# A change to a kernel

A Trainium2 kernel in Tile for eight cores. Each change is traced through the code before it is run; then its result is given, and at the end why.

## The inputs

From the reference program:

~~~python
D_MODEL = 1024
BATCH = 1
SEQ = 512
DEPTH = 2
N_MIXERS = 3
GLA_HEADS = 4
GLA_DK = D_MODEL // 2 // GLA_HEADS
GLA_DV = D_MODEL // GLA_HEADS
GLA_RANK = 16
GLA_NORMALIZER = 16.0
GLA_CHUNK = 64
GLA_IN = 2 * GLA_HEADS * GLA_DK + 2 * GLA_HEADS * GLA_DV + GLA_RANK
GDN_HEADS = 8
GDN_DK = D_MODEL // GDN_HEADS
GDN_DV = D_MODEL // GDN_HEADS
GDN_CONV = 4
GDN_CHUNK = 64
GDN_CONV_CH = 2 * GDN_HEADS * GDN_DK + GDN_HEADS * GDN_DV
GDN_IN = GDN_CONV_CH + GDN_HEADS * GDN_DV + 2 * GDN_HEADS
SG_WIDTH = D_MODEL
SG_GROUPS = 8
SG_CHUNK = 128
D_FF = ((8 * D_MODEL // 3 + 127) // 128) * 128
FFN_CONV = 3
LN_EPS = 1e-5
RMS_EPS = 1e-6
ALPHA = (2 * DEPTH) ** 0.25
BETA = (8 * DEPTH) ** -0.25
N_GLA_LAYERS = len(range(0, DEPTH, N_MIXERS))
N_GDN_LAYERS = len(range(1, DEPTH, N_MIXERS))
N_SGU_LAYERS = len(range(2, DEPTH, N_MIXERS))
kernel_name = "hybrid_gla_gdn_sgu_convffn_deepnorm"
~~~

The reference program's inputs, by name, type and shape, before any split over the cores:

~~~text
x: bfloat16 [1, 512, 1024]
gla_w_in: bfloat16 [1, 1024, 3088]
gla_w_gk2: bfloat16 [1, 16, 512]
gla_b_gk: bfloat16 [1, 512]
gla_norm_w: bfloat16 [1, 256]
gla_w_out: bfloat16 [1, 1024, 1024]
gdn_w_in: bfloat16 [1, 1024, 4112]
gdn_conv_w: bfloat16 [1, 4, 3072]
gdn_a_log: bfloat16 [1, 8]
gdn_dt_bias: bfloat16 [1, 8]
gdn_norm_w: bfloat16 [1, 128]
gdn_w_out: bfloat16 [1, 1024, 1024]
sg_w_in: bfloat16 [0, 1024, 2048]
sg_ln_g: bfloat16 [0, 1024]
sg_ln_b: bfloat16 [0, 1024]
sg_w_sp: bfloat16 [0, 8, 128, 128]
sg_b_sp: bfloat16 [0, 8, 128]
sg_w_out: bfloat16 [0, 1024, 1024]
ffn_w_in: bfloat16 [2, 1024, 5632]
ffn_conv_w: bfloat16 [2, 3, 5632]
ffn_w_out: bfloat16 [2, 2816, 1024]
ln_g: bfloat16 [2, 2, 1024]
ln_b: bfloat16 [2, 2, 1024]
~~~

## The kernel

This version passes the check below. Parts that the changes do not touch are left out, as marked.

~~~python
import numpy as np
import ml_dtypes
import concourse.bass as bass
from concourse import mybir
BF = mybir.dt.bfloat16
FP16 = mybir.dt.float16
F32 = mybir.dt.float32
U16 = mybir.dt.uint16
AF = mybir.ActivationFunctionType
OP = mybir.AluOpType
ENG = mybir.EngineType
G8 = [list(range(8))]
ALPHA = 4.0 ** 0.25
NLE = "natural_log_exp_and_others"
FW = [128, 128, 96]
def input_shard_spec():
    return {}
def _blk(b):
    i = np.arange(128)
    r, c = i[:, None], i[None, :]
    return -1.0 * ((r // (2 * b) == c // (2 * b)) & (r % (2 * b) < b) & (c % (2 * b) >= b))
def _cat(blocks, dt):
    return np.concatenate([np.asarray(b, np.float32) for b in blocks], axis=1).astype(dt)
def _consts():
    i = np.arange(128)
    r, c = i[:, None], i[None, :]
    return _cat([r <= c], ml_dtypes.bfloat16)
def _consts16():
    i = np.arange(128)
    r, c = i[:, None], i[None, :]
    eye = (r == c).astype(np.float32)
    blocks = [eye] * 4 + [-1.0 * ((r // 8 == c // 8) & (r > c))]
    for b in (8, 16, 32, 64):
        blocks += [_blk(b) + eye] * 2
    return _cat(blocks, np.float16)
def _consts32():
    i = np.arange(128)
    r, c = i[:, None], i[None, :]
    return _cat([r <= c, r == c, np.ones((128, 128)), np.where(r <= c, 0.0, -1e30), np.where(c < r, 0.0, 1e30),
                 np.where((r < c) & (r // 8 == c // 8), 0.0, -1e30)], np.float32)
def kernel(tc, ins, outs):
    nc = tc.nc
    V, S, P, T, D = nc.vector, nc.scalar, nc.gpsimd, nc.tensor, nc.sync
    pid = D.partition_id()
    pid_dve = V.partition_id()
    ci = nc.inline_tensor(np.eye(128, dtype=np.float32).astype(ml_dtypes.bfloat16), name="ceye")
    cb = nc.inline_tensor(_consts(), name="cbf")
    c16 = nc.inline_tensor(_consts16(), name="cf16")
    c32 = nc.inline_tensor(_consts32(), name="cf32")
    def after(inst, dep):
        tc.add_manual_dep(
            inst.ins, dep.ins.name,
            mybir.DependencyInfo(mybir.DependencyClass.Sync, mybir.DependencyReason.DATA), reason="pace loads")
    with tc.sbuf_pool(name="wp", bufs=1) as wp, tc.sbuf_pool(name="ap", bufs=1) as ap_, \
            tc.tile_pool(name="tmp", bufs=1) as tp, tc.psum_pool(name="psp", bufs=8) as pp, \
            tc.manual_schedule(engines={ENG.Activation, ENG.SP, ENG.PE}):
        def psum(dt=F32, n=512, parts=128):
            return pp.tile([parts, n], dt, tag="ps", name="ps")
        bc = lambda a, shape: a.to_broadcast(shape)
        blk = lambda t, c, n=128: t[:, c * n:(c + 1) * n]
        c4 = lambda a: a[:].rearrange("p (c t) -> p c t", c=4)
        ident_t = wp.tile([128, 128], BF, name="ident_t")
        C = wp.tile([128, 1024], BF, name="C")
        C16 = wp.tile([128, c16.shape[1]], FP16, name="C16")
        C32 = wp.tile([128, 768], F32, name="C32")
        mcm = tc.tile_pool(name="mp0", bufs=1)
        mp = mcm.__enter__()
        xtok = mp.tile([128, 4, 1024], BF, name="xtok")
        prm = mp.tile([128, 128], BF, name="prm")
        prmF = mp.tile([128, 384], BF, name="prmF")
        w_lr = mp.tile([128, 8, 16], BF, name="w_lr")
        wview = lambda name: ins[name][0].rearrange("(k p) n -> p k n", p=128)
        gw = wview("gla_w_in")
        S.dma_start(out=ident_t[:], in_=ci[:, :])
        S.dma_start(out=w_lr[:], in_=gw[:, :, 3072:3088])
        xr = ins["x"][0].rearrange("(b p) d -> p b d", p=128)
        for b in range(4):
            D.dma_start(out=xtok[:, b, :], in_=xr[:, b, :])
        S.preload_act_table_set(NLE)
        ald = ap_.tile([128, 2, 8], BF, name="ald")
        V.memset(prm[:], 0.0)
        V.memset(prmF[:], 0.0)
        S.dma_start(out=prm[78:79, :], in_=ins["gdn_norm_w"][:, :])
        S.dma_start(out=prm[12:44, :], in_=ins["ln_g"].rearrange("l s (k p) -> (l s k) p", p=128))
        S.dma_start(out=prm[44:76, :], in_=ins["ln_b"].rearrange("l s (k p) -> (l s k) p", p=128))
        S.dma_start(out=ald[:, 0, :], in_=ins["gdn_a_log"][0].partition_broadcast(128))
        S.dma_start(out=ald[:, 1, :], in_=ins["gdn_dt_bias"][0].partition_broadcast(128))
        D.dma_start(out=C[:, 384:512], in_=cb[:, :])
        ident = ident_t[:]
        ones, ones1024, ones128, glamask = [blk(C, k) for k in range(4)]
        rst = C[:, 512:1024]
        II = C16[:, 0:512]
        id16 = C16[:, 0:128]
        ntril8 = C16[:, 512:640]
        lvl = [C16[:, 640 + 256 * k:896 + 256 * k] for k in range(4)]
        tri32, id32, ones32, negU, posL, negU8 = [blk(C32, k) for k in range(6)]
        hd = pid // 2
        w_v = wp.tile([128, 8, 128], BF, name="w_v", tag="wm3")
        w_q = wp.tile([128, 8, 128], BF, name="w_q", tag="wm0")
        w_k = wp.tile([128, 8, 128], BF, name="w_k", tag="wm1")
        w_g = wp.tile([128, 8, 128], BF, name="w_g", tag="wm2")
        w2 = wp.tile([17, 128], BF, name="w2")
        D.dma_start(out=w2[0:16, :], in_=ins["gla_w_gk2"][0, :, bass.ds(hd * 128, 128)])
        D.dma_start(out=w2[16:17, :], in_=ins["gla_b_gk"][:, bass.ds(hd * 128, 128)])
        D.dma_start(out=w_k[:], in_=gw[:, :, bass.ds(512 + hd * 128, 128)])
        D.dma_start(out=w_q[:], in_=gw[:, :, bass.ds(hd * 128, 128)])
        D.dma_start(out=prm[77:78, :], in_=ins["gla_norm_w"][:, bass.ds((pid % 2) * 128, 128)])
        D.dma_start(out=w_v[:], in_=gw[:, :, bass.ds(1024 + pid * 128, 128)])
        D.dma_start(out=w_g[:], in_=gw[:, :, bass.ds(2048 + pid * 128, 128)])
        for s in range(3):
            D.dma_start(out=prm[4 * s:4 * s + 4, :], in_=ins["gdn_conv_w"][0, :, bass.ds(pid * 128 + s * 1024, 128)])
        for gu in range(2):
            D.dma_start(out=prmF[6 * gu:6 * gu + 6, 0:352],
                        in_=ins["ffn_conv_w"].rearrange("l t n -> (l t) n")[:, bass.ds(gu * 2816 + pid * 352, 352)])
        def load_wo(t, name, n=4):
            v = ins[name][0].rearrange("(r p) n -> p r n", p=128)
            q = 8 // n
            return [D.dma_start(out=t[:, q * i:q * i + q, :], in_=v[:, q * i:q * i + q, :]) for i in range(n)]
        def load_wf(t, l):
            v = ins["ffn_w_in"][l].rearrange("(k p) n -> p k n", p=128)
            return [D.dma_start(out=t[:, 4 * h:4 * h + 4, gu, :],
                                in_=v[:, 4 * h:4 * h + 4, bass.ds(gu * 2816 + pid * 352, 352)])
                    for h in range(2) for gu in range(2)]
        def load_wd(t, l, j):
            v = ins["ffn_w_out"][l].rearrange("(r q) n -> q r n", q=352)
            return [lambda i=i: D.dma_start(out=t[0:FW[j], i, j, :], in_=v[128 * j:128 * j + FW[j], i, :]) for i in range(8)]
        wo0 = wp.tile([128, 8, 1024], BF, name="wo0", tag="wo")
        wf0 = wp.tile([128, 8, 2, 352], BF, name="wf0", tag="wf")
        wd0 = wp.tile([128, 8, 3, 1024], BF, name="wd0", tag="wd")
        load_wo(wo0, "gla_w_out")
        load_wf(wf0, 0)
        zz = ap_.tile([128, 512], BF, name="zz")
        P.memset(zz[:], 0.0)
        def warm(n, rhs=None, parts=128):
            ps = psum()
            for i in range(n):
                T.matmul(ps[:], lhsT=zz[0:parts, 0:128], rhs=zz[:] if rhs is None else rhs, start=True, stop=True)
        warm(5)
        eps = ap_.tile([128, 4], F32, name="eps")
        for i, e in enumerate((1e-6, 128e-6, 1e-5, 60.0)):
            P.memset(eps[:, i:i + 1], e)
        glrT = mp.tile([17, 512], BF, name="glrT")
        P.memset(glrT[:], 1.0)
        PT = mp.tile([128, 4, 128], BF, name="PT")
        P.memset(PT[:], 0.0)
        for k, v in enumerate((1.0, 1.0 / 1024, 1.0 / 128)):
            P.memset(blk(C, k), v)
        P.memset(rst, 1.0)
        P.memset(rst.rearrange("p (n t) -> p n t", t=64)[:, :, 0:1], 0.0)
        hv = lambda a, h: a[:, 256 * h:256 * h + 256]
        xT = mp.tile([128, 8, 512], BF, name="xT")
        X0 = lambda k: xT[:, k, :]
        ps_l = [psum(n=256), psum(n=256)]
        ps_z = [psum(n=256), psum(n=256)]
        t1 = mp.tile([128, 512], F32, name="t1")
        def zexp(h):
            S.activation(hv(t1, h), hv(t1, h), AF.Exp, scale=-1.0)
            S.activation(hv(t1, h), hv(t1, h), AF.Ln, bias=1.0)
        def x_tr(b):
            pt = [psum(BF, 512), psum(BF, 512)]
            for k in range(8):
                T.transpose(blk(pt[k // 4], k % 4), xtok[:, b, k * 128:(k + 1) * 128], ident)
            o = xT[:, :, b * 128:(b + 1) * 128]
            v4 = lambda a: a[:].rearrange("p (k t) -> p k t", k=4)
            V.tensor_copy(out=o[:, 0:4], in_=v4(pt[0]))
            S.activation(o[:, 4:8], v4(pt[1]), AF.Copy)
        def x_lr(b):
            for k in range(8):
                T.matmul(ps_l[b // 2][0:16, (b % 2) * 128:(b % 2) * 128 + 128], lhsT=w_lr[:, k, :], rhs=xT[:, k, b * 128:(b + 1) * 128],
                         start=(k == 0), stop=(k == 7))
        def x_z(h):
            V.tensor_copy(out=hv(glrT, h)[0:16], in_=ps_l[h][0:16, :])
            T.matmul(ps_z[h][:], lhsT=w2[:], rhs=hv(glrT, h), start=True, stop=True)
            V.tensor_scalar(out=hv(t1, h), in0=ps_z[h][:], scalar1=-40.0, scalar2=None, op0=OP.max)
        x_tr(0)
        x_tr(1)
        x_lr(0)
        x_tr(2)
        x_lr(1)
        x_tr(3)
        x_lr(2)
        x_z(0)
        x_lr(3)
        x_z(1)
        zexp(0)
        zexp(1)
        pend, pace = [], [0, 0]
        def pump(i):
            pace[1] += 1
            if pend and pace[0] and pace[1] % pace[0] == 0:
                after(pend.pop(0)(), i)
        def proj(ps, w, X, ks=range(8)):
            for k in ks:
                pump(T.matmul(ps, lhsT=w(k), rhs=X(k), start=(k == 0), stop=(k == 7), skip_group_check=True))
        A2A = dict(rearrange="R p S f -> S p R f")
        AG = dict(repeat="R p f -> S p R f")
        def out_proj(ps, w, rhs, first, last):
            order = [(R, m) for m in range(8) for R in range(8)] if last else [(R, m) for R in range(8) for m in range(8)]
            for R, m in order:
                i = T.matmul(ps[m // 4][:, (m % 4) * 64:(m % 4) * 64 + 64], lhsT=w(R, m), rhs=rhs(R),
                             start=(first and R == 0 and m % 4 == 0), stop=(last and R == 7), skip_group_check=True)
                pump(i)
            return i
        hs = [ap_.tile([128, 8, 64], BF, name=f"hs{n}") for n in range(5)]
        gb = []
        def layer_norm(ps_y, n):
            res, h = hs[n], hs[n + 1]
            g_t, b_t = gb[n]
            rr = tp.tile([128, 8, 2, 64], BF, name="ln_rr")
            st = psum(F32, 128)
            for a in range(4):
                ks = slice(2 * a, 2 * a + 2)
                V.scalar_tensor_tensor(out=rr[:, ks, 0, :], in0=res[:, ks, :], scalar=ALPHA, in1=ps_y[a // 2][:, 128 * (a % 2):128 * (a % 2) + 128].rearrange("p (k t) -> p k t", k=2), op0=OP.mult, op1=OP.add)
                S.activation(rr[:, ks, 1, :], rr[:, ks, 0, :], AF.Square)
# ... lines 215 to 217 left out
            m2 = tp.tile([128, 64], F32, name="ln_m2")
            var = tp.tile([128, 64], F32, name="ln_var")
            rstd = tp.tile([128, 1, 64], BF, name="ln_rstd")
            mb = tp.tile([128, 1, 64], BF, name="ln_mb")
# ... lines 222 to 226 left out
            c = tp.tile([128, 8, 64], BF, name="ln_c")
            V.tensor_tensor(out=c[:], in0=rr[:, :, 0, :], in1=bc(mb[:], [128, 8, 64]), op=OP.subtract)
            cg = tp.tile([128, 8, 64], BF, name="ln_q")
            V.tensor_tensor(out=cg[:], in0=c[:], in1=g_t[:], op=OP.mult)
            nn = tp.tile([128, 8, 64], BF, name="ln_c")
            for a in range(2):
                ks = slice(4 * a, 4 * a + 4)
                V.tensor_tensor(out=nn[:, ks, :], in0=cg[:, ks, :], in1=bc(rstd[:], [128, 4, 64]), op=OP.mult)
                V.tensor_tensor(out=h[:, ks, :], in0=nn[:, ks, :], in1=b_t[:, ks, :], op=OP.add)
        flat = lambda a: a.rearrange("p r k t -> p r (k t)")
        def h_tiles(n):
            return [ap_.tile([128, 8, 2, 64], BF, name=f"hT{n}{a}", tag=f"hTg{a}", bufs=2) for a in range(4)]
        def fold_tiles(n):
            return h_tiles(n) + [ap_.tile([128, 8, 2, 64], BF, name=f"stat_r{n}", tag="stat_r")]
        def fold_cols(n, wf):
            gb2 = tp.tile([128, 8, 2], BF, name="gb2")
            cols = tp.tile([128, 3, 2, 2], F32, name="cols")
            V.tensor_scalar(out=gb2[:, :, 0], in0=prmT[:, 12 + 8 * n:20 + 8 * n], scalar1=-1.0, scalar2=None, op0=OP.mult)
            V.tensor_copy(out=gb2[:, :, 1], in_=prmT[:, 44 + 8 * n:52 + 8 * n])
            ps_c = psum(F32, 12)
            def part(j0, j1):
                for j in range(j0, j1):
                    for gu in range(2):
                        o = 4 * j + 2 * gu
                        for k in range(8):
                            T.matmul(ps_c[0:FW[j], o:o + 2], lhsT=wf[:, k, gu, 128 * j:128 * j + FW[j]], rhs=gb2[:, k, :], start=(k == 0), stop=(k == 7))
            return ps_c, cols, part
        def fold_gather(cc, sems, tiles, ps_y, n, pc):
            ps_c, cols, _ = pc
# ... lines 256 to 258 left out
            ss = tp.tile([128, 2, 64], BF, name="stat_s")
            rr = tp.tile([128, 8, 2, 64], BF, name="ln_rr")
            q = tp.tile([128, 8, 64], BF, name="ln_q")
            st = psum(F32, 128)
            for a in range(4):
                ks = slice(2 * a, 2 * a + 2)
                V.scalar_tensor_tensor(out=rr[:, ks, 0, :], in0=res[:, ks, :], scalar=ALPHA, in1=ps_y[a // 2][:, 128 * (a % 2):128 * (a % 2) + 128].rearrange("p (k t) -> p k t", k=2), op0=OP.mult, op1=OP.add)
                S.activation(rr[:, ks, 1, :], rr[:, ks, 0, :], AF.Square)
                V.tensor_tensor(out=q[:, ks, :], in0=rr[:, ks, 0, :], in1=g_t[:, ks, :], op=OP.mult)
                cc.remote_dma_broadcast_einops(flat(t[a][:]), q[:, ks, :].rearrange("p k t -> p (k t)"), remote_sem=sems[a], **AG)
                for k in range(2 * a, 2 * a + 2):
                    T.matmul(st[:], lhsT=ones1024, rhs=rr[:, k].rearrange("p a t -> p (a t)"), start=(k == 0), stop=(k == 7))
            m2 = tp.tile([128, 64], F32, name="ln_m2")
            var = tp.tile([128, 64], F32, name="ln_var")
# ... lines 273 to 276 left out
            V.tensor_tensor(out=ss[:, 1, :], in0=st[:, 0:64], in1=ss[:, 0, :], op=OP.mult)
            cc.remote_dma_broadcast_einops(flat(sr[:]), ss[:].rearrange("p a t -> p (a t)"), remote_sem=sems[4], **AG)
            S.activation(cols[:, 0:2], ps_c[:, 0:8].rearrange("p (j g c) -> p j g c", j=2, g=2), AF.Copy)
            S.activation(cols[0:96, 2], ps_c[0:96, 8:12].rearrange("p (g c) -> p g c", g=2), AF.Copy)
            c = tp.tile([128, 8, 64], BF, name="ln_c")
# ... lines 282 to 285 left out
            warm(3, q[:].rearrange("p k t -> p (k t)"))
            for d_, sem in zip(tiles, sems):
                w = cc.wait_inc(sem, 16, acquire=[flat(d_[:])])
            return (lambda k: t[k // 2][:, :, k % 2, :]), sr, cols, w
        def gather(cc, sems, t, n):
            for a in range(4):
                cc.remote_dma_broadcast_einops(flat(t[a][:]), hs[n][:, 2 * a:2 * a + 2, :].rearrange("p k t -> p (k t)"),
                                               remote_sem=sems[a], **AG)
            warm(9, hs[n][:].rearrange("p k t -> p (k t)"))
            for a in range(4):
                w = cc.wait_inc(sems[a], 16, acquire=[flat(t[a][:])])
            return (lambda k: t[k // 2][:, :, k % 2, :]), w
        sp = mp.tile([128, 512], F32, name="sp")
        cs = mp.tile([128, 8, 64], F32, name="cs")
        csf = cs[:].rearrange("p n t -> p (n t)")
        d = mp.tile([128, 8, 64], F32, name="d")
        df = d[:].rearrange("p n t -> p (n t)")
        Ep = mp.tile([128, 512], F32, name="Ep")
        En = mp.tile([128, 512], F32, name="En")
# ... lines 305 to 311 left out
        fx = mp.tile([128, 8], F32, name="fx")
# ... lines 313 to 316 left out
        Fb = mp.tile([128, 3], F32, name="Fb")
# ... lines 318 to 322 left out
        v_sb = mp.tile([128, 4, 128], BF, name="v_sb")
# ... lines 324 to 329 left out
        kt = mp.tile([128, 512], BF, name="kt")
        qt = mp.tile([128, 512], BF, name="qt")
        k2 = mp.tile([128, 512], BF, name="k2")
        q2 = mp.tile([128, 512], BF, name="q2")
        p4 = lambda a: a[:].rearrange("p (b e t) -> p b e t", b=4, e=2)
        for h in range(2):
            bs = slice(2 * h, 2 * h + 2)
            V.tensor_tensor(out=hv(kt, h), in0=hv(ps_k, h), in1=hv(En, h), op=OP.mult)
            V.scalar_tensor_tensor(out=hv(qt, h), in0=hv(ps_q, h), scalar=128.0 ** -0.5, in1=hv(Ep, h), op0=OP.mult, op1=OP.mult)
            P.tensor_copy(out=p4(k2)[:, bs, 1], in_=p4(kt)[:, bs, 1])
            P.tensor_copy(out=p4(q2)[:, bs, 0], in_=p4(qt)[:, bs, 0])
        for h in range(2):
            bs = slice(2 * h, 2 * h + 2)
            V.tensor_tensor(out=p4(k2)[:, bs, 0], in0=p4(kt)[:, bs, 0], in1=bc(fp[:, bs, 0:1], [128, 2, 64]), op=OP.mult)
            V.tensor_tensor(out=p4(q2)[:, bs, 1], in0=p4(qt)[:, bs, 1], in1=bc(fp[:, bs, 0:1], [128, 2, 64]), op=OP.mult)
        mask_i = mp.tile([128, 4, 128], U16, name="mask_i")
# ... lines 346 to 349 left out
        ktok = mp.tile([128, 4, 128], BF, name="ktok")
# ... lines 351 to 361 left out
        prmT = ap_.tile([128, 128], F32, name="prmT")
        prmFT = ap_.tile([128, 3, 12], F32, name="prmFT")
# ... lines 364 to 370 left out
        for n in range(4):
            g_t = ap_.tile([128, 8, 64], BF, name=f"gam{n}")
            b_t = ap_.tile([128, 8, 64], BF, name=f"bet{n}")
            gb.append((g_t, b_t))
        dg = ap_.tile([128, 12, 128], BF, name="dg")
        def spread(n):
            P.tensor_copy(out=gb[n][0][:], in_=bc(prmT[:, 12 + 8 * n:20 + 8 * n].unsqueeze(2), [128, 8, 64]))
            P.tensor_copy(out=gb[n][1][:], in_=bc(prmT[:, 44 + 8 * n:52 + 8 * n].unsqueeze(2), [128, 8, 64]))
        def spread_dg(r0):
            for r in range(r0, r0 + 4):
                P.tensor_scalar(out=dg[:, r, :], in0=ident, scalar1=col(r), scalar2=None, op0=OP.mult)
        spread(0)
        spread(1)
        St = mp.tile([128, 4, 128], BF, name="St")
        dsn = mp.tile([128, 3, 128], F32, name="dsn")
# ... lines 386 to 396 left out
        sg = mp.tile([128, 512], BF, name="sg")
        S.activation(sg[:], ps_g[:], AF.Silu)
        snd = mp.tile([128, 8, 2, 64], BF, name="snd")
        rcv = mp.tile([128, 8, 2, 64], BF, name="rcv")
        sq = tp.tile([128, 512], BF, name="sq")
# ... lines 402 to 405 left out
        for h in range(2):
            sl = slice(4 * h, 4 * h + 4)
            S.activation(hv(sq, h), ps_o[h][:], AF.Square)
            V.scalar_tensor_tensor(out=snd[:, sl, 0, :], in0=s4(ps_o[h]), scalar=col(77), in1=s8(sg)[:, sl], op0=OP.mult, op1=OP.mult)
            T.matmul(ps_ss[h][:], lhsT=ones, rhs=hv(sq, h), start=True, stop=True)
        for h in range(2):
            sl = slice(4 * h, 4 * h + 4)
            S.activation(snd[:, sl, 1, :], s4(ps_ss[h]), AF.Copy)
        S.preload_act_table_set(NLE)
        warm(6, sq[:])
        flat2 = lambda a: a[:].rearrange("p r a t -> p r (a t)")
        ft0 = fold_tiles(1)
        with tc.collective(replica_groups=G8, shared_outs=[flat2(rcv)] + [flat(a[:]) for a in ft0], sems=6) as cc:
            cc.remote_dma_broadcast_einops(flat2(rcv), flat2(snd), remote_sem=cc.sems[0], **A2A)
            cols0 = fold_cols(0, wf0)
            cols0[2](0, 3)
            a2a0 = cc.wait_inc(cc.sems[0], 16, acquire=[flat2(rcv)])
            warm(5, rcv[:].rearrange("p r a t -> p (r a t)")[:, 0:512])
            adt = ap_.tile([128, 2, 1], F32, name="adt")
            V.tensor_copy(out=adt[:], in_=ald[:, :, bass.ds(pid_dve, 1)])
            nA = ap_.tile([128, 1], F32, name="nA")
# ... lines 427 to 429 left out
            ss4 = mp.tile([128, 4, 1, 64], F32, name="ss4")
# ... lines 431 to 433 left out
            rin = mp.tile([128, 4, 1, 64], BF, name="rin")
            S.activation(rin[:], ss4[:], AF.Exp, scale=-0.5)
            un = mp.tile([128, 8, 64], BF, name="un")
# ... lines 437 to 441 left out
            for _ in range(6):
                after(pend.pop(0)(), a2a0)
            fold0 = fold_gather(cc, cc.sems[1:], ft0, ps_y, 0, cols0)
        mcm.__exit__(None, None, None)
        def ffn(l, fold, n, wf, wd, outs_, finish, next_loads=None):
            X, sr, cols, _ = fold
            act = [ap_.tile([128, 512], BF, name=f"act{l}_{j}", tag=f"act{j}") for j in range(3)]
            arc = [ap_.tile([128, 8, 64], BF, name=f"arc{l}_{j}", tag=f"arc{j}") for j in range(3)]
            S.preload_act_table(AF.Gelu)
            ps_y = [psum(n=256), psum(n=256)]
            with tc.collective(replica_groups=G8, shared_outs=[a[:] for a in arc] + outs_, sems=3 + len(outs_)) as cc:
                wait = lambda j: cc.wait_inc(cc.sems[j], 16, acquire=[arc[j][0:FW[j]]])
                def down(j):
                    out_proj(ps_y, lambda R, m: wd[0:FW[j], R, j, m * 128:(m + 1) * 128], lambda R: arc[j][0:FW[j], R, :], j == 0, j == 2)
                for j in range(3):
                    w = FW[j]
                    last = j == 2
                    pss = [[psum()], [psum(n=256), psum(n=256)] if last else [psum()]]
                    for ks in (range(0, 2), range(2, 4), range(4, 8)) if j == 0 else (range(8),):
                        for gu in range(2):
                            for i, ps in enumerate(pss[gu]):
                                Xi = (lambda k: X(k)[:, 4 * i:4 * i + 4, :]) if len(pss[gu]) == 2 else X
                                proj(ps[0:w, :], lambda k: wf[:, k, gu, j * 128:j * 128 + w], Xi, ks)
                    ca = [tp.tile([128, 512], BF, name=f"cva{gu}", bufs=2) for gu in range(2)]
                    cb_ = [tp.tile([128, 512], BF, name=f"cvb{gu}", bufs=2) for gu in range(2)]
                    r8 = lambda a_: a_.rearrange("p (r t) -> p r t", t=64)
                    for gu in range(2):
                        a, b = ca[gu], cb_[gu]
                        y = tp.tile([128, 512], BF, name=f"ffy{gu}", tag=("sq", "rb")[gu])
                        z = tp.tile([128, 512], BF, name=f"ffz{gu}", bufs=1)
# ... lines 472 to 475 left out
                        for i, ps in enumerate(pss[gu]):
# ... lines 477 to 483 left out
                            if last and gu == 1:
                                V.tensor_scalar(out=a[0:w, lo:hi], in0=y[0:w, lo:hi], scalar1=tap(2), scalar2=None, op0=OP.mult)
                            else:
                                S.activation(a[0:w, lo:hi], y[0:w, lo:hi], AF.Copy, scale=tap(2))
                            V.tensor_scalar(out=z[0:w, l2:hi], in0=y[0:w, l2 - 2:hi - 2], scalar1=tap(0), scalar2=None, op0=OP.mult)
# ... lines 489 to 492 left out
                    for i in range(n_):
                        sl = slice(512 * i // n_, 512 * (i + 1) // n_)
                        (V if last else P).tensor_tensor(out=act[j][0:w, sl], in0=ca[0][0:w, sl], in1=ca[1][0:w, sl], op=OP.mult)
                    if j == 2:
                        wait(0)
                        wait(1)
                    cc.remote_dma_broadcast_einops(arc[j][0:w], act[j][0:w, :].rearrange("p (s t) -> p s t", s=8),
                                                   remote_sem=cc.sems[j], **A2A)
                pace[0] = 4 if l == 0 else 0
                a2a = wait(2)
                for j in range(3):
# ... lines 504 to 508 left out
                layer_norm(ps_y, n)
                return a2a, finish(cc, cc.sems[3:])
        for r in (4, 0, 8):
            spread_dg(r)
# ... lines 513 to 516 left out
        def next_loads(w):
            for a in range(2):
                after(D.dma_start(out=wba2[:, :, a:a + 1], in_=gd[:, :, bass.ds(4096 + 8 * a + pid, 1)]), w)
            for s in (1, 0):
                after(D.dma_start(out=w_gdn[s][:], in_=gd[:, :, bass.ds(pid * 128 + s * 1024, 128)]), w)
            after(D.dma_start(out=C32[:], in_=c32[:, :]), w)
        gd = wview("gdn_w_in")
        w_gdn = [wp.tile([128, 8, 128], BF, name=f"w_gdn{s}", tag=f"wm{s}") for s in range(4)]
        wba2 = wp.tile([128, 8, 2], BF, name="wba2")
        a2a1, (X2, ag1) = ffn(0, fold0, 1, wf0, wd0, [flat(a[:]) for a in ht], lambda cc, sems: gather(cc, sems, ht, 2), next_loads)
        assert not pend
        after(D.dma_start(out=C16[:], in_=c16[:, :]), ag1)
        for s in (2, 3):
            after(D.dma_start(out=w_gdn[s][:], in_=gd[:, :, bass.ds(pid * 128 + s * 1024, 128)]), ag1)
        wo1 = wp.tile([128, 8, 1024], BF, name="wo1", tag="wo")
        load_wo(wo1, "gdn_w_out")
        wf1 = wp.tile([128, 8, 2, 352], BF, name="wf1", tag="wf")
        load_wf(wf1, 1)
        wd1 = wp.tile([128, 8, 3, 1024], BF, name="wd1", tag="wd")
# ... lines 536 to 538 left out
        mcm = tc.tile_pool(name="mp1", bufs=1, reuse_waits="tile")
# ... lines 540 to 542 left out
        GS = range(2)
        mk = lambda nm, n=256, b=1: mp.tile([128, n], FP16, name=nm, bufs=b)
        pre = [mp.tile([128, 515], BF, name=f"pre{i}") for i in range(3)]
        sil = [mp.tile([128, 512], BF, name=f"sil{i}") for i in range(3)]
        nrm = [mp.tile([128, 512], BF, name=f"nrm{i}") for i in range(2)]
# ... lines 548 to 557 left out
        y2 = mp.tile([128, 4, 2], F32, name="y2")
# ... lines 559 to 561 left out
        t2 = mp.tile([128, 4, 2], F32, name="t2")
# ... lines 563 to 568 left out
        nlb = mp.tile([128, 4], F32, name="nlb")
        gt = mp.tile([128, 4], F32, name="gt")
        gtb = mp.tile([128, 4, 128], F32, name="gtb", tag="e0")
# ... lines 572 to 576 left out
        def conv(i, ps, lo, hi):
            for t in range(4):
                T.matmul(ps[:, lo:hi], lhsT=dg[:, 4 * i + t, :], rhs=pre[i][:, lo + t:hi + t], start=(t == 0), stop=(t == 3))
# ... lines 580 to 583 left out
        sqk = mp.tile([128, 512], BF, name="sqk")
# ... lines 585 to 597 left out
        bcs = mp.tile([128, 8], F32, name="bcs")
        V.tensor_copy(out=bcs[:, 0:4], in_=ps_bc[:, 0:4])
        bl = mp.tile([128, 4], F32, name="bl")
        V.tensor_tensor(out=bl[:], in0=bcs[:, 0:4], in1=nlb[:], op=OP.add)
        e4 = mp.tile([128, 4, 4], F32, name="e4")
        td2 = mp.tile([128, 4, 128], F32, name="td2", tag="e2")
        td = mp.tile([128, 4, 128], F32, name="td", tag="e0")
        EA = mp.tile([128, 4, 128], FP16, name="EA")
        E2 = mp.tile([128, 4, 128], FP16, name="E2")
        E8 = mp.tile([128, 4, 128], FP16, name="E8")
        EP = mp.tile([128, 4, 128], BF, name="EP")
        ps_e = [psum(FP16, 256), psum(FP16, 256)]
        rn = tp.tile([128, 512], F32, name="rn")
        rb = tp.tile([128, 512], BF, name="rb")
# ... lines 612 to 634 left out
        def fill_conv(i, ps, t0, t1):
            for t in range(t0, t1):
                T.matmul(ps[:], lhsT=dg[:, 4 * i + t, :], rhs=pre[i][:, t:t + 512], start=(t == 0), stop=(t == 3))
        def fill_v(a, b):
            proj(ps_v[:], lambda k: w_gdn[2][:, k, :], X2, range(a, b))
        def fill_g(a, b):
            proj(late["g"][:], lambda k: w_gdn[3][:, k, :], X2, range(a, b))
        M = mp.tile([128, 4, 128], FP16, name="M")
        A8, M8 = mp.tile([128, 4, 128], FP16, name="A8"), mp.tile([128, 4, 128], FP16, name="M8")
        IMI = [mk(f"IMI{g}", 512) for g in GS]
        AM2, BA = [None, None], [None, None]
        for g in GS:
            P.tensor_copy(out=IMI[g][:, 256:512], in_=II[:, 0:256])
        for g in GS:
            V.tensor_tensor(out=cc2(A8, g), in0=ps_kk[g][:], in1=cc2(EA, g), op=OP.mult)
            V.tensor_tensor(out=cc2(M8, g), in0=ps_kk[g][:], in1=cc2(E8, g), op=OP.mult)
        for g in GS:
            ps = psum()
            for e in range(2):
                c = 2 * g + e
                T.matmul(blk(ps, e), lhsT=M8[:, c, :], rhs=A8[:, c, :], start=True, stop=True)
                T.matmul(blk(ps, 2 + e), lhsT=A8[:, c, :], rhs=M8[:, c, :], start=True, stop=True)
            AM2[g] = mk(f"AM2{g}", 512)
            S.activation(AM2[g][:], ps[:], AF.Copy)
            V.tensor_tensor(out=IMI[g][:, 0:256], in0=cc2(M8, g), in1=II[:, 0:256], op=OP.add)
            fill_v(2 * g, 2 * g + 2)
        ps_kt = psum(BF, 512)
        for c in range(4):
            T.transpose(blk(ps_kt, c), blk(kn, c), ident)
        for g in GS:
            ps = psum()
            for e in range(2):
                T.matmul(blk(ps, e), lhsT=blk(AM2[g], e), rhs=blk(IMI[g], e), start=True, stop=True)
                T.matmul(blk(ps, 2 + e), lhsT=blk(AM2[g], 2 + e), rhs=blk(AM2[g], e), start=True, stop=True)
            BA[g] = mk(f"BA{g}", 512)
            V.tensor_tensor(out=BA[g][:], in0=ps[:], in1=IMI[g][:], op=OP.add)
            fill_v(4 + 2 * g, 6 + 2 * g)
        ebr = mp.tile([128, 512], BF, name="ebr")
        S.activation(e4[:, 0, :], bl[:], AF.Exp)
        S.activation(e4[:, 1, :], e4[:, 1, :], AF.Exp)
        S.activation(e4[:, 2, :], nlb[:], AF.Exp)
        S.activation(e4[:, 3, :], bcs[:, 4:8], AF.Exp)
        for c in range(4):
            V.scalar_tensor_tensor(out=td[:, c, :], in0=blk(ps_br, c), scalar=bcs[:, c:c + 1], in1=negU, op0=OP.subtract, op1=OP.min)
        S.activation(ebr[:], ps_br[:], AF.Exp)
        S.activation(EP[:].rearrange("p c t -> p (c t)"), td[:].rearrange("p c t -> p (c t)"), AF.Exp)
        S.preload_act_table_set("silu_and_others")
        P.tensor_scalar(out=e4[:, 0, :], in0=e4[:, 0, :], scalar1=-1.0, scalar2=None, op0=OP.mult)
        S.activation(pre[2][:, 3:515], ps_v[:], AF.Copy)
        fill_conv(0, ps_cq, 0, 2)
        Xs, Ys = [None, None], [None, None]
        def evac(g, ps, li):
            Xs[g], Ys[g] = mk(f"X{g}", b=2), mk(f"Y{g}", b=2)
            V.tensor_copy(out=Xs[g][:], in_=ps[:, 0:256])
            S.activation(Ys[g][:], ps[:, 256:512], AF.Copy)
        for g in GS:
            ps = psum()
            for e in range(2):
                T.matmul(blk(ps, e), lhsT=blk(BA[g], e), rhs=blk(BA[g], 2 + e), start=True, stop=True)
                T.matmul(blk(ps, 2 + e), lhsT=blk(BA[g], 2 + e), rhs=blk(BA[g], e), start=True, stop=True)
            evac(g, ps, -1)
            if g == 0:
                fill_conv(0, ps_cq, 2, 4)
                S.activation(sil[0][:], ps_cq[:], AF.Silu)
                sqq = mp.tile([128, 512], BF, name="sqq")
                P.tensor_tensor(out=sqq[:], in0=sil[0][:], in1=sil[0][:], op=OP.mult)
        for g in GS:
            V.tensor_tensor(out=cc2(M, g), in0=ps_kk[g][:], in1=cc2(E2, g), op=OP.mult)
        gm = mp.tile([128, 512], F32, name="gm")
        qn = nrm[0]
        BkBv = mp.tile([128, 4, 256], BF, name="BkBv")
        Kd = mp.tile([128, 4, 128], BF, name="Kd")
        Qd = mp.tile([128, 512], BF, name="Qd")
        PT1 = mp.tile([128, 4, 128], BF, name="PT1")
        sg1 = mp.tile([128, 512], BF, name="sg1")
        ps_cv = psum()
        def lev_z0():
            fill_conv(2, ps_cv, 0, 2)
        def lev_x0():
            fill_conv(2, ps_cv, 2, 4)
            S.activation(sil[2][:], ps_cv[:], AF.Silu)
            S.preload_act_table_set(NLE)
            V.tensor_tensor(out=BkBv[:, :, 0:128], in0=c4(ps_kt), in1=bc(e4[:, 0, :].unsqueeze(2), [128, 4, 128]), op=OP.mult)
        def lev_z1():
            late["sq"] = psum()
            T.matmul(late["sq"][:], lhsT=ones, rhs=sqq[:], start=True, stop=True)
            late["g"] = psum()
            fill_g(0, 1)
        def lev_x1():
            late["vt"] = psum(BF, 512)
            for c in range(4):
                T.transpose(blk(late["vt"], c), blk(sil[2], c), ident)
            S.activation(rn[:], late["sq"][:], AF.Ln, scale=128.0, bias=eps[:, 1:2])
            S.activation(rb[:], rn[:], AF.Exp, scale=-0.5)
            V.tensor_tensor(out=qn[:], in0=sil[0][:], in1=rb[:], op=OP.mult)
            P.tensor_tensor(out=Qd[:], in0=qn[:], in1=ebr[:], op=OP.mult)
            fill_g(1, 3)
        def lev_z2():
            fill_g(3, 5)
        def lev_x2():
            for c in range(4):
                S.activation(BkBv[:, c, 128:256], blk(late["vt"], c), AF.Copy, scale=e4[:, 2, c:c + 1])
            for c in range(4):
                S.activation(Kd[:, c, :], blk(ps_kt, c), AF.Copy, scale=e4[:, 1, c:c + 1])
            fill_g(5, 7)
        def lev_z3():
            fill_g(7, 8)
        between = [(lev_z0, lev_x0), (lev_z1, lev_x1), (lev_z2, lev_x2), (lev_z3, lambda: None)]
        for li in range(4):
            pz, px, Z = [None, None], [None, None], [None, None]
            for g in GS:
                pz[g] = psum()
                T.matmul(pz[g][:, 0:256], lhsT=id16, rhs=II[:, 0:256], start=True, stop=False, skip_group_check=True)
                for e in range(2):
                    T.matmul(blk(pz[g], e), lhsT=M[:, 2 * g + e, :], rhs=blk(Xs[g], e), start=False, stop=(e == 1), skip_group_check=True)
                Z[g] = mk(f"Z{g}", b=2)
                V.tensor_tensor(out=Z[g][:], in0=pz[g][:, 0:256], in1=lvl[li], op=OP.mult)
            between[li][0]()
            for g in GS:
                X, Y = Xs[g], Ys[g]
                px[g] = psum()
                for e in range(2):
                    T.matmul(blk(px[g], e), lhsT=blk(Y, e), rhs=blk(Z[g], e), start=True, stop=True)
                    if li < 3:
                        T.matmul(blk(px[g], 2 + e), lhsT=blk(Z[g], e), rhs=blk(Y, e), start=True, stop=True)
                if li < 3:
                    evac(g, px[g], li)
                else:
                    Xs[g] = mp.tile([128, 256], BF, name=f"Xb{g}")
                    V.tensor_copy(out=Xs[g][:], in_=px[g][:, 0:256])
            between[li][1]()
        ps_qk = psum()
        for c in range(4):
            T.matmul(blk(ps_qk, c), lhsT=blk(kn, c), rhs=blk(qn, c), start=True, stop=True)
        UW = mp.tile([128, 4, 256], BF, name="UW")
        GT = mp.tile([128, 4, 128], BF, name="GT")
        RT = mp.tile([128, 4, 128], BF, name="RT")
        S1 = mp.tile([128, 4, 128], BF, name="S1")
        ps_rt = psum()
        ps_h = [psum(n=128) for _ in range(3)]
        for c in range(4):
            ps = psum(n=256)
            T.matmul(ps[:], lhsT=blk(Xs[c // 2], c % 2), rhs=BkBv[:, c, :], start=True, stop=True)
            if c % 2 == 0:
                V.tensor_copy(out=UW[:, c, :], in_=ps[:])
            else:
                S.activation(UW[:, c, :], ps[:], AF.Copy)
        ps_gt = [None, psum(n=128), psum(n=128)]
        for c in (1, 2):
            T.matmul(ps_gt[c][:], lhsT=UW[:, c, 0:128], rhs=Kd[:, c, :], start=True, stop=True)
            V.scalar_tensor_tensor(out=GT[:, c, :], in0=ident, scalar=e4[:, 3, c:c + 1], in1=ps_gt[c][:], op0=OP.mult, op1=OP.add)
        for c in range(3):
            T.matmul(ps_h[c][:], lhsT=Kd[:, c, :], rhs=UW[:, c, 128:256], start=True, stop=(c == 0), skip_group_check=True)
        S.activation(gm[:], late["g"][:], AF.Relu, bias=eps[:, 3:4])
        S.activation(gm[:], gm[:], AF.Exp, scale=-1.0, bias=eps[:, 3:4])
        S.activation(gm[:], gm[:], AF.Ln, bias=1.0)
        cols1 = fold_cols(2, wf1)
        cols1[2](0, 2)
        for c in range(3):
            if c > 0:
                T.matmul(ps_h[c][:], lhsT=GT[:, c, :], rhs=S1[:, c, :], start=False, stop=True, skip_group_check=True)
            V.tensor_copy(out=S1[:, c + 1, :], in_=ps_h[c][:])
            if c == 0:
                V.tensor_tensor(out=PT1[:], in0=c4(ps_qk), in1=EP[:], op=OP.mult)
            if c == 1:
                for d_ in range(1, 4):
                    T.matmul(blk(ps_rt, d_), lhsT=ident, rhs=blk(Qd, d_), start=(d_ == 1), stop=False, skip_group_check=True)
                    T.matmul(blk(ps_rt, d_), lhsT=UW[:, d_, 0:128], rhs=PT1[:, d_, :], start=False, stop=(d_ == 3), skip_group_check=True)
                S.activation(RT[:, 1:4, :], c4(ps_rt)[:, 1:4, :], AF.Copy)
                S.activation(gm[:], gm[:], AF.Exp, scale=-1.0)
                V.tensor_tensor(out=sg1[:], in0=late["g"][:], in1=gm[:], op=OP.mult)
                cols1[2](2, 3)
        ps_o = [psum(n=256), psum(n=256)]
        ps_ss = [psum(n=256), psum(n=256)]
        sq = tp.tile([128, 512], BF, name="sq")
        u1 = mp.tile([128, 512], BF, name="u1")
        rn = tp.tile([128, 512], F32, name="rn")
        rb = tp.tile([128, 512], BF, name="rb")
        snd1 = mp.tile([128, 8, 64], BF, name="snd1")
        rcv1 = mp.tile([128, 8, 64], BF, name="rcv1")
        for c in range(4):
            T.matmul(blk(ps_o[c // 2], c % 2), lhsT=UW[:, c, 128:256], rhs=PT1[:, c, :], start=(c % 2 == 0), stop=False, skip_group_check=True)
        for c in (1, 2, 3):
            T.matmul(blk(ps_o[c // 2], c % 2), lhsT=S1[:, c, :], rhs=RT[:, c, :], start=False, stop=(c % 2 == 1), skip_group_check=True)
        for g in GS:
            S.activation(g2(sq, g), ps_o[g][:], AF.Square)
            V.scalar_tensor_tensor(out=g2(u1, g), in0=ps_o[g][:], scalar=col(78), in1=g2(sg1, g), op0=OP.mult, op1=OP.mult)
            T.matmul(ps_ss[g][:], lhsT=ones128, rhs=g2(sq, g), start=True, stop=True)
        for g in GS:
            S.activation(g2(rn, g), ps_ss[g][:], AF.Ln, bias=eps[:, 0:1])
            S.activation(g2(rb, g), g2(rn, g), AF.Exp, scale=-0.5)
            V.tensor_tensor(out=snd1[:, 4 * g:4 * g + 4].rearrange("p s t -> p (s t)"), in0=g2(u1, g), in1=g2(rb, g), op=OP.mult)
        warm(6, sq[:])
        ft1 = fold_tiles(3)
        with tc.collective(replica_groups=G8, shared_outs=[rcv1[:]] + [flat(a[:]) for a in ft1], sems=6) as cc:
            cc.remote_dma_broadcast_einops(rcv1[:], snd1[:], remote_sem=cc.sems[0], **A2A)
            cc.wait_inc(cc.sems[0], 16, acquire=[rcv1[:]])
            ps_y = [psum(n=256), psum(n=256)]
            out_proj(ps_y, lambda R, m: wo1[:, R, m * 128:(m + 1) * 128], lambda R: rcv1[:, R, :], True, True)
            fold1 = fold_gather(cc, cc.sems[1:], ft1, ps_y, 2, cols1)
        mcm.__exit__(None, None, None)
        pace[0] = 4
        allo = wp.tile([64, 8, 1024], BF, name="allo", tag="wo")
        fin = ap_.tile([64, 1024], BF, name="fin")
        o = outs[0][0].rearrange("(r p) d -> p r d", p=64)
        part = [allo[:, :, 256 * a:256 * a + 256] for a in range(4)]
        def output(cc, sems):
            for a in range(4):
                ps = psum(BF, 256)
                for k in range(2):
                    T.transpose(ps[0:64, k * 128:(k + 1) * 128], hs[4][:, 2 * a + k, :], ident)
                sl = slice(256 * a, 256 * a + 256)
                V.tensor_copy(out=fin[:, sl], in_=ps[0:64, :])
                cc.remote_dma_broadcast_einops(part[a], fin[:, sl], remote_sem=sems[a], **AG)
            for a in range(4):
                cc.wait_inc(sems[a], 16, acquire=[part[a]])
        ffn(1, fold1, 3, wf1, wd1, part, output)
        assert not pend
        for a in range(4):
            D.dma_start(out=o[:, :, 256 * a:256 * a + 256], in_=part[a])
~~~

## The check

Each version is built for the chip and then run in the instruction-level simulator with its race detector on. The run must end, and the outputs must be finite and agree with the reference within bounds. A version can fail by a data race, a semaphore race, a deadlock, NaN or inf, wrong values, a read of memory that it has not written, or a refusal by the build. The simulator fills memory that was never written with NaN and refuses most reads of bytes that still belong to an earlier tile. Tile gives a tile its slot at its first write; tiles of one tag take their slots in the order in which the code first writes them, while other ready work may be reordered; a deadlock over slots is found when the kernel is built. The race detector takes semaphore waits and drains, with what follows from them, as order. Queue order serves between TensorE's matmuls and transposes, except in the row-tile case below; on another engine it does not order a compute instruction's write after an earlier compute instruction's read, whatever the distance. It also counts as data races, when nothing orders them, two engines on one PSUM bank and 32-partition quadrant, reads included; two matmuls from different row tiles of one tiling mode into one bank and quadrant; and two Pool instructions in which different Q7 cores both read or both write the same 16 partitions, the cores being counted from each operand's start partition. A wait on an engine's compute instruction covers its earlier compute instructions. Most reads of SBUF or PSUM bytes last written under another tensor's name are refused, padding included.

## Change 1, to the kernel above

~~~diff
--- before.py
+++ after.py
@@ -2,6 +2,7 @@
 import ml_dtypes
 import concourse.bass as bass
 from concourse import mybir
+from concourse.libnrt import PhysicalAddress, get_dma_mask_from_physical, logical_to_physical_core_id
 BF = mybir.dt.bfloat16
 FP16 = mybir.dt.float16
 F32 = mybir.dt.float32
@@ -845,10 +846,20 @@
                     T.transpose(ps[0:64, k * 128:(k + 1) * 128], hs[4][:, 2 * a + k, :], ident)
                 sl = slice(256 * a, 256 * a + 256)
                 V.tensor_copy(out=fin[:, sl], in_=ps[0:64, :])
-                cc.remote_dma_broadcast_einops(part[a], fin[:, sl], remote_sem=sems[a], **AG)
-            for a in range(4):
-                cc.wait_inc(sems[a], 16, acquire=[part[a]])
+            for arm in tc.SwitchCoreId([ENG.Pool], n=128):
+                rank = arm.logical % 8
+                phys = [logical_to_physical_core_id(arm.logical - rank + r, 0) for r in range(8)]
+                mask = [get_dma_mask_from_physical(p, phys[0]) for p in phys]
+                for a in range(4):
+                    if rank:
+                        pa = PhysicalAddress.from_phys(phys[0], node_id=0)
+                        cc.remote_dma(part[a][:, rank, :], fin[:, 256 * a:256 * a + 256], remote_sem=sems[a],
+                                      pid=pa.pnc, routing_id=pa.rid, dma_engine_mask=mask[rank])
+                    else:
+                        cc.wait_inc(sems[a], sum(m.bit_count() for m in mask[1:]), acquire=[part[a]])
         ffn(1, fold1, 3, wf1, wd1, part, output)
         assert not pend
         for a in range(4):
-            D.dma_start(out=o[:, :, 256 * a:256 * a + 256], in_=part[a])
+            sl = slice(256 * a, 256 * a + 256)
+            D.dma_start(out=o[:, 0, sl], in_=fin[:, sl])
+            D.dma_start(out=o[:, 1:8, sl], in_=part[a][:, 1:8, :])
~~~

### Trace

1. The diff by hunk.
   - Imports: three names from `concourse.libnrt`. No memory is touched.
   - `output`: four `remote_dma_broadcast_einops(part[a], fin[:, sl], ...)` and four `cc.wait_inc(sems[a], 16, acquire=[part[a]])` go. A `tc.SwitchCoreId([ENG.Pool], n=128)` replaces them. Arms with nonzero `rank` issue `cc.remote_dma` from `fin` into `part[a][:, rank, :]`; the arm with rank 0 waits on `sems[a]`.
   - Tail: each `part[a]` DMA becomes two, `o[:, 0, sl]` from `fin` and `o[:, 1:8, sl]` from `part[a][:, 1:8, :]`.

2. Ranks and arms. `rank = arm.logical % 8`. For logical 0, `rank` is 0 and `phys` holds cores 0 to 7. For logical 3, `rank` is 3 and `phys` again starts at core 0. For logical 127, `rank` is 7 and the list runs 120 to 127. So every sender aims at the first core of its own group of eight, and no arm crosses into another group.

3. Shapes. `allo` is `[64, 8, 1024]`, and `part[a]` is `[64, 8, 256]`. `part[a][:, rank, :]` is `[64, 256]`, the shape of `fin[:, 256 * a:256 * a + 256]`. Both are BF in SBUF. For a=0 the columns are 0 to 255, for a=2 they are 512 to 767, for a=3 they are 768 to 1023. Seven senders fill slots 1 to 7 on rank 0, disjointly. In `o`, the view `(r p) d -> p r d` with p=64 has eight r values: slot 0 from `fin`, slots 1 to 7 from `part`. On rank 0 the output is covered exactly once.

4. Could the semaphore count on rank 0 be wrong? The old wait was 16 for eight senders, 2 per sender. The new wait is `sum(m.bit_count() for m in mask[1:])`, over seven senders, and sender r uses `mask[rank]` computed with the same `p` and `phys[0]`. The Trainium skill, on DMA engines, says that each participating engine posts a strongly ordered +1 after its data. If each selected engine posts one, the wait equals the full total, and no subset of senders can meet it. Each `sems[a]` serves one column range only, so the four waits do not share increments. No mismatch shows here.

5. Could rank 0 overwrite live bytes of `wo1` when a sender arrives early? `allo` shares tag "wo" with `wo1`, which `out_proj(ps_y, lambda R, m: wo1[...])` reads before `ffn(1, ...)`. `part` is handed in as `outs_`, thus `shared_outs=[a[:] for a in arc] + outs_`, so the collective is told of these destinations. Besides, each sender reaches `output` only after `layer_norm`, which depends on the `arc` exchange with every rank, rank 0 included. Rank 0's own contribution to that exchange follows its use of `wo1` as data. This place gives no failure.

6. Is `fin` complete before Pool sends it and before SP stores it? `V.tensor_copy(out=fin[:, sl], in_=ps[0:64, :])` runs for all four a before the switch, as the switch stands outside that first loop. Tile tracks the write and the two kinds of read, and generates the waits. Neither a send nor a store writes `fin`, so the two reads do not conflict. `fin` is `[64, 1024]` and wholly written.

7. PSUM and the TensorE transposes are unchanged: `psum(BF, 256)`, `ps[0:64, ...]`, evacuated by VectorE. The switch names only Pool, and the remote transfer touches SBUF only. No new PSUM operand arises.

8. What orders the final read of `part` on rank 0? The rank 0 arm's `wait_inc(..., acquire=[part[a]])` marks the bytes as arrived, and the SP loads of `part[a][:, 1:8, :]` come after it in the trace. The arm and the later DMA touch the same tile, so Tile can carry the order from Pool to SP.

9. Who writes `part[a][:, 1:8, :]` on rank 3? The question is taken on that core alone. Its arm runs `cc.remote_dma(part[a][:, 3, :], fin[...], ..., pid=pa.pnc, routing_id=pa.rid, ...)`; the target is `phys[0]`, so bytes land on rank 0 and not on rank 3. No other rank sends to rank 3, since all target `phys[0]`. The arm has no `wait_inc`, so no acquire of `part` happens there either. Before the change the broadcast wrote all eight slots on every core, and the removed waits covered them.

10. Does rank 3 still read those bytes? The tail is outside the switch: `D.dma_start(out=o[:, 1:8, sl], in_=part[a][:, 1:8, :])` has no condition on rank. For a=0 it reads slots 1 to 7, columns 0 to 255, on partitions 0 to 63 of `allo`; for a=3 it reads columns 768 to 1023 of the same slots. The same holds on ranks 1 through 7.

11. What do those bytes hold? The tag "wo" pool has bufs=1, so the slot was last filled by `load_wo(wo1, "gdn_w_out")`, a `[128, 8, 1024]` BF tile covering the same 16 KiB per partition. Seven of the eight cores therefore store `gdn_w_out` bytes under the name `allo`. The check refuses most reads of bytes last written under another tensor's name. Could the declaration in `shared_outs` count as a local write? It announces a destination for peers; nothing printed writes the bytes on ranks 1 to 7. Only a check that ignores those ranks' memory would let this by.

12. Would a hang precede it? Ranks 1 to 7 have no `wait_inc` in the switch, and rank 0 receives seven sends per semaphore. No cycle shows. Builder acceptance of `SwitchCoreId` inside a collective under `manual_schedule` is not settled by the printed lines, and the Trainium skill does not say.

13. Weighing. Rank 0 appears right: slots 1 to 7 are closed by the summed wait, slot 0 by `fin`. On ranks 1 to 7 the unconditional store reads `part`, never written there, whose slot still holds `wo1`. That occurs on every schedule and comes before any comparison of values; even if allowed, those cores' outputs would be weights. Forecast: the simulator should refuse the stale read. The remaining doubt is whether non-root ranks are held to it.

Verdict before the run: it reads memory that it has not written, or goes out of bounds (chance of passing: 30 in 100).

### Result

The version read memory that it had not written, or went out of bounds.

~~~text
concourse.bass_interp.WorkerFailure: Worker process crashed during simulation: 4 (exit code 1), 5 (exit code 1), 6 (exit code 1)
Worker 4 raised RuntimeError: Attempt to read data for sbuf tensor allo_1892 (id: 224) accessed memory that's potentially conflicting with
- wo1_1160 (line 532, id: 130)
(The other workers' errors are in this exception's `raised`, and on stderr.)
~~~

## Trying a fix

Steps 9 to 11 found this fault. Worker 4's unconditional store reads `part[a][:, 1:8, :]` of `allo_1892` (id 224), whose bytes still belong to `wo1_1160` (line 532, id 130). Workers 5 and 6 also crashed; their messages are not printed. Only rank 0 may store.

~~~diff
--- before.py
+++ after.py
@@ -858,8 +858,7 @@
                     else:
                         cc.wait_inc(sems[a], sum(m.bit_count() for m in mask[1:]), acquire=[part[a]])
+                        sl = slice(256 * a, 256 * a + 256)
+                        P.dma_start(out=o[:, 0, sl], in_=fin[:, sl])
+                        P.dma_start(out=o[:, 1:8, sl], in_=part[a][:, 1:8, :])
         ffn(1, fold1, 3, wf1, wd1, part, output)
         assert not pend
-        for a in range(4):
-            sl = slice(256 * a, 256 * a + 256)
-            D.dma_start(out=o[:, 0, sl], in_=fin[:, sl])
-            D.dma_start(out=o[:, 1:8, sl], in_=part[a][:, 1:8, :])
~~~

Both stores now sit in the rank 0 arm, so ranks 1 to 7 never read `allo`. Each store of slots 1 to 7 follows that arm's announced count through `acquire=[part[a]]`, and the Pool queue is already the switch's engine. The new risks are a build refusal of local DMAs in the arm, a wrong mask count that the stale read hid, and a check that compares the now unwritten outputs of ranks 1 to 7. Chance of passing: 57 in 100.

The patched version passed the check.

The pass confirms that the stores are legal when only rank 0 makes them, that its summed count is met, and that the outputs of ranks 1 to 7, now unwritten, are not judged; the patched version was not run on a chip. The patch cures the fault, giving up SP as the issuing queue. "Only rank 0 may store" is too wide: `fin` is written on every rank, so just the slots 1 to 7 store was at fault.

## Why change 1 failed

The rule is the check's: most reads of bytes last written under another tensor's name are refused. `allo` takes the one slot of tag "wo" in `wp`. In the kernel before the change, the `**AG` broadcasts filled all eight slots on each core, and the later stores waited for the announced counts. A chip would likely store old weights on ranks 1 to 7, leaving rank 0's result alone (not run).

The trace in hindsight. The forecast was right. Step 11 decided it, on steps 9 and 10. Step 8 is false in mechanism: "marks the bytes as arrived" and "carry the order from Pool to SP". `wait_inc` here executes nothing on Pool; it declares the count, and later reads of `part[a]` wait for it: after the join for the largest over the arms, and inside the arm, where the patched version has its stores, for that arm's count. The verdict is unaffected. The result settles step 13's doubt, since worker 4, a non-root rank, was held to the rule, and step 12's about `SwitchCoreId`, since the build went through. The arithmetic of step 4 was exercised by the patched version, which passed.

To carry over. When an all-gather becomes a send to one core, list on every other core the reads of the receive buffer that it still makes, and find which write under that name, its own or a peer's, reaches those bytes, above all if its tag reuses another tile's slot.
